# A change to a kernel

A Trainium2 kernel in raw Bass. Each change is traced through the code before it is run; then its result is given, and at the end why.

## The inputs

From the reference program:

~~~python
D_MODEL = 1024
BATCH = 1
SEQ = 256
DEPTH = 1
DEC_BATCH = 1
DEC_SEQ = 512
PAST_LEN = 128
MIX_WIDTH = D_MODEL
HG_HEADS = 4
HG_KEY_DIM = 128
HG_VAL_DIM = (MIX_WIDTH // 2) // HG_HEADS
HG_FWIDTH = HG_HEADS * HG_KEY_DIM
HG_WIDTH = HG_HEADS * HG_VAL_DIM
HG_CHUNK = 64
DA_HEADS = 4
DA_QK_DIM = 64
DA_VAL_DIM = 2 * DA_QK_DIM
DA_QK_WIDTH = DA_HEADS * 2 * DA_QK_DIM
DA_WIDTH = DA_HEADS * DA_VAL_DIM
ROT_DIM = DA_QK_DIM // 4
ROPE_THETA = 500000.0
Q_BLOCK = 128
N_EXPERTS = 16
CAPACITY_FACTOR = 2
D_FF = 2816
NORM_EPS = 1e-6
IN_WIDTHS = (HG_FWIDTH, HG_FWIDTH, HG_FWIDTH, HG_WIDTH, HG_WIDTH, DA_QK_WIDTH, DA_QK_WIDTH, DA_WIDTH)
IN_WIDTH = HG_FWIDTH * 3 + HG_WIDTH * 2 + DA_QK_WIDTH * 2 + DA_WIDTH
kernel_name = "hymba_hgrn2_diffattn_ec_moe_encoder"
_drawn_inputs = setup_inputs
def setup_inputs(seed: int = 0) -> dict:
    key = jax.random.key(seed)
    ks = jax.random.split(key, 20)
    def nrm(k, shape, scale):
        return jax.random.normal(k, shape, jnp.float32) * scale
    def gain(k, shape):
        return 1.0 + 0.02 * jax.random.normal(k, shape, jnp.float32)
    return {
        "x_prompt": nrm(ks[0], (BATCH, SEQ, D_MODEL), 1.0),
        "x_sample": nrm(ks[1], (DEC_BATCH, DEC_SEQ, D_MODEL), 1.0),
        "norm1_w": gain(ks[2], (DEPTH, D_MODEL)),
        "w_in": nrm(ks[3], (DEPTH, D_MODEL, IN_WIDTH), D_MODEL ** -0.5),
        "hg_lb_fwd": nrm(ks[4], (DEPTH + 1, HG_FWIDTH), 0.1),
        "hg_lb_bwd": nrm(ks[5], (DEPTH + 1, HG_FWIDTH), 0.1),
        "hg_norm_w": gain(ks[6], (DEPTH, HG_VAL_DIM)),
        "q_norm_w": gain(ks[7], (DEPTH, DA_QK_DIM)),
        "k_norm_w": gain(ks[8], (DEPTH, DA_QK_DIM)),
        "lambda_q1": nrm(ks[9], (DEPTH, DA_QK_DIM), 0.1),
        "lambda_k1": nrm(ks[10], (DEPTH, DA_QK_DIM), 0.1),
        "lambda_q2": nrm(ks[11], (DEPTH, DA_QK_DIM), 0.1),
        "lambda_k2": nrm(ks[12], (DEPTH, DA_QK_DIM), 0.1),
        "subln_w": gain(ks[13], (DEPTH, DA_VAL_DIM)),
        "w_out": nrm(ks[14], (DEPTH, MIX_WIDTH, D_MODEL), MIX_WIDTH ** -0.5),
        "norm2_w": gain(ks[15], (DEPTH, D_MODEL)),
        "router_w": nrm(ks[16], (DEPTH, D_MODEL, N_EXPERTS), D_MODEL ** -0.5),
        "w1": nrm(ks[17], (DEPTH, N_EXPERTS, D_MODEL, D_FF), D_MODEL ** -0.5),
        "w3": nrm(ks[18], (DEPTH, N_EXPERTS, D_MODEL, D_FF), D_MODEL ** -0.5),
        "w2": nrm(ks[19], (DEPTH, N_EXPERTS, D_FF, D_MODEL), D_FF ** -0.5),
    }
def setup_inputs(seed=0):
    import zlib
    import numpy as np
    out = dict(_drawn_inputs(seed))
    spreads = {}
    factors = {'hg_lb_fwd': 8.0,
     'hg_lb_bwd': 8.0,
     'hg_norm_w': 4.407,
     'q_norm_w': 3.783,
     'k_norm_w': 4.399,
     'lambda_q1': 5.688,
     'lambda_k1': 8.0,
     'subln_w': 3.867,
     'norm2_w': 4.108,
     'lambda_q2': 7.163,
     'lambda_k2': 8.0}
    for name, (base, spread) in spreads.items():
        noise = np.random.default_rng([zlib.crc32(name.encode()), seed]).standard_normal(out[name].shape)
        drawn = base * np.exp(spread * noise) if base else spread * noise
        out[name] = __import__('jax').numpy.asarray(drawn.astype(out[name].dtype))
    for name, factor in factors.items():
        out[name] = (out[name] * factor).astype(out[name].dtype)
    return out
~~~

## The kernel

This version passes the check below. Parts that the changes do not touch are left out, as marked.

~~~python
from contextlib import ExitStack
import numpy as np
import concourse.bass as bass
from concourse import mybir
F32 = mybir.dt.float32
F32R = mybir.dt.float32r
U32 = mybir.dt.uint32
U8 = mybir.dt.uint8
ALU = mybir.AluOpType
ACT = mybir.ActivationFunctionType
AX = mybir.AxisListType
P = 128
D = 1024
KT = D // P
PROMPT, SAMPLE = 256, 512
T = PROMPT + SAMPLE
TILES = T // P
PROMPT_TILES = PROMPT // P
HEADS = 4
# ... lines 20 to 27 left out
SAMPLE_TILES = 4
# ... lines 29 to 36 left out
HG_PIECES = (6, 7)
LEVELS = [64, 32, 16, 8, 4, 2, 1]
NL = len(LEVELS)
STEPS = 1 + NL
GROUP = 2
PREPS = [(step, g * GROUP + i) for g in range(HEADS // GROUP) for step in range(STEPS + 1) for i in range(GROUP)]
LUS = [u for u in PREPS if u[0] < STEPS]
KEY_BUFS = 3
SPARSE = 8
PREP_AT = [3 * (i + 1) for i in range(SPARSE)] + [26 + i * 34 // 28 for i in range(len(PREPS) - SPARSE)]
LU_AT = [PREP_AT[PREPS.index(u)] for u in LUS]
PRODUCTS = {2: 0, 4: 384, 8: 576, 16: 672, 32: 720, 64: 744}
STAGES = 4
STATE_UNITS = [(0, 0), (1, 1), (0, 2), (1, 5), (0, 3), (1, 4), (0, 4), (1, 3)]
ATT_UNITS = TILES * HEADS
GLA_AT = 1
OUT_AT = 11
WO_EARLY = 5
WO_AT = 10
WO_LATE_AT = {18: 5, 20: 6, 22: 7}
NORM_AT = 20
# ... lines 58 to 63 stand in the diff
GROUPS = [(0, SAMPLE_TILES), (SAMPLE_TILES, TILES)]
FF = 2816
FT = FF // P
CAP_P, CAP_S = 2 * PROMPT // EXPERTS, 2 * SAMPLE // EXPERTS
CAPS = [CAP_S, CAP_P]
WIDTHS = [SAMPLE, PROMPT]
SAMPLE_ROUNDS = CAP_S // 8
ROUNDS_DURING = 6
SLOTS = CAP_P + CAP_S
BLOCK_W = [1024, 1024, 768]
BLOCK_AT = [0, 1024, 2048]
BLOCK_KT = [[3, 3, 2], [3, 3, 2], [4, 4]]
NB = len(BLOCK_W)
UP = [(b, m, sum(BLOCK_KT[b][:i]), n) for b in range(NB) for m in range(2) for i, n in enumerate(BLOCK_KT[b])]
W2_KT = [3, 2, 3, 3, 3, 2, 3, 3]
W2_AT = [sum(W2_KT[:j]) for j in range(len(W2_KT))]
CHUNKS = len(UP) + len(W2_KT)
FIRST = {(b, m): min(c for c, u in enumerate(UP) if u[:2] == (b, m)) for b in range(NB) for m in range(2)}
LAST = {(b, m): max(c for c, u in enumerate(UP) if u[:2] == (b, m)) for b in range(NB) for m in range(2)}
RING = 6
SPLIT = 3
EARLY = 2
CHUNK = 3 * D
# ... lines 87 to 90 left out
def build(nc, x, norm1, w_in, lbf, lbb, hgw, qw, kw, lams, subw, w_out, norm2, rw, w1, w3, w2,
# ... lines 92 to 95 left out
    def sem(name):
        return perm.enter_context(nc.semaphore(name))
# ... lines 98 to 121 left out
    neg_max = sb(perm, "neg_max", [P, ATT_UNITS, 2])
    exp_sum = sb(perm, "exp_sum", [P, ATT_UNITS, 2])
    exp_r = sb(perm, "exp_r", [P, ATT_UNITS, 2])
# ... lines 125 to 132 left out
    x_in = sb(first, "x_in", [P, TILES, D])
    x_scaled = sb(first, "x_scaled", [P, TILES, D])
    norm1_bc = sb(first, "norm1_bc", [P, D])
# ... lines 136 to 138 left out
    mixed = sb(mixed_stack, "mixed", [P, TILES, D])
# ... lines 140 to 147 left out
    before = ExitStack()
# ... lines 149 to 169 left out
    wo_raw = [sb(att, f"wo_raw{i}", [P, D], side="right") for i in range(2)]
    sq_o = sb(att, "sq_o", [P, D], side="right")
# ... lines 172 to 176 left out
    woh, wol = [None] * KT, [None] * KT
    def w_out_parts(ks):
        for k in ks:
            woh[k] = sb(outp, f"wo_high{k}", [P, D], F32R)
        for k in ks:
            wol[k] = sb(outp, f"wo_low{k}", [P, D], F32R)
    w_out_parts(range(4))
    hg = [sb(outp, f"hg{i}", [P, HW]) for i in range(2)]
    w_out_parts(range(WO_EARLY, KT))
    x_again = [sb(outp, f"x_again{i}", [P, D]) for i in range(2)]
# ... lines 187 to 189 left out
    w_out_parts(range(4, WO_EARLY))
    xtt += [sb(outp, "h_t1", [P, KT, P])]
    norm2_bc = sb(outp, "norm2_bc", [P, D])
# ... lines 193 to 211 left out
    xe = sb(moe, "xe", [SLOTS, D])
    xeh = sb(moe, "xe_high", [P, KT, SLOTS], F32R)
    xel = sb(moe, "xe_low", [P, KT, SLOTS], F32R)
    y_sb = sb(moe, "y_rows", [SLOTS, D])
# ... lines 216 to 218 left out
    pair = [perm.enter_context(nc.psum_tensor(f"pair{i}", [P, 1024], F32)) for i in range(4)]
    PA, PB, PC, PD = pair
# ... lines 221 to 270 left out
    kd_t = sem("kdec_transposed")
    kd_ev = sem("kdec_evacuated")
    u_mm = sem("update_mm")
    s_done = sem("state_done")
    sc_mm = sem("scores_mm")
    mx_done = sem("score_max")
    ex_done = sem("score_exp")
    pd_v = sem("probs_v")
    pd_rdy = sem("probs_ready")
    pt_mm = sem("probs_transposed")
    pt_ev = sem("probs_t_evacuated")
    pv_mm = sem("pv_mm")
    ao_ev = sem("attention_out")
    go_mm = sem("gla_mm")
    go_ev = sem("gla_out")
    o_sq = sem("out_squares")
    o_red = sem("out_squares_used")
    g_sq = sem("gla_squares")
    g_red = sem("gla_squares_used")
    o_std = sem("out_std")
    o_v = sem("out_v")
    o_eps = sem("out_eps_squares")
    wo_in = [sem(f"wo_in{i}") for i in range(2)]
    woh_done = sem("wo_high_done")
    wol_done = sem("wo_low_done")
    xa_in = [sem(f"x_again_in{i}") for i in range(2)]
    hg_in = [sem(f"hg_in{i}") for i in range(2)]
    mix_v = sem("mix_v")
    mix_rdy = sem("mix_ready")
    mt_mm = sem("mix_transposed")
    mth_done = sem("mix_high_done")
    mtl_done = sem("mix_low_done")
    wo_mm = sem("wo_mm")
    h_done = sem("h_done")
    h_sq = sem("h_squares")
    h_out = [sem(f"h_out{t}") for t in range(TILES)]
    h_mean = sem("h_mean_squares")
    h_std = sem("h_std")
    h_rstd = sem("h_rstd")
    rw_done = sem("router_w_scaled")
    xt_done = sem("xt_done")
    xt_out = sem("xt_out")
    ht_mm = sem("h_transposed")
    ht_a = sem("h_t_first_half_evacuated")
    ht_v = sem("h_t_second_half_evacuated")
    lg_mm = sem("logits_mm")
    lg_ev = sem("logits_evacuated")
    rt_v = sem("router_v")
    rt_exp = sem("router_exp")
# ... lines 320 to 331 left out
    hid_done = sem("hid_done")
    t_mm = sem("t_mm")
    th_done = sem("t_high_done")
    tl_done = sem("t_low_done")
    xe_in = sem("xe_in")
    y_half = sem("y_first_half")
    y_ev = sem("y_evacuated")
    y_out = sem("y_scattered")
    y_free = sem("y_rows_free")
    NCONST = 5
    def tile(t):
        return slice(t * P, (t + 1) * P)
    def mixes_to(i):
        return sum(1 for step, _ in LUS[:i + 1] if step > 0)
    def products_to(i):
        step, h = PREPS[i]
        return sum(1 for s, _ in PREPS[:PREPS.index((step - 1, h)) + 1] if 1 <= s < STEPS)
    def across(buf, h, m, t=None):
        at = buf[:, h, 0, :]
        t0, n = (0, T) if t is None else (t * P, P)
        return bass.AP(at.tensor, at.offset + t0, [list(at.ap[0]), [2 * m, n // (2 * m)], [T + m, 2], [1, m]])
    def split_slot_free(hc):
        old = hc - 2
        return (fm_mm, 2 * old + 2) if old < FM_PIECES else (tm_mm, TILES * (old - FM_PIECES + 1))
    def scores_of(a):
        return pair[a % 2]
    KDEC, GLA = PC[:, 0:512], PC[:, 512:1024]
    PV, PT = PD[:, 0:512], PD[:, 512:1024]
    LOGITS = PC[:, 512:512 + EXPERTS]
    def mix_bank():
        return PC[:, :].rearrange("p (k n) -> p k n", k=KT)
    def h_bank(half):
        return PD[:, half * 512:(half + 1) * 512].rearrange("p (k n) -> p k n", k=4)
    def chunk_view(buf, c):
        k, n = (UP[c][3], BLOCK_W[UP[c][0]]) if c < len(UP) else (W2_KT[c - len(UP)], D)
        return buf[:, 0:k * n].rearrange("p (k n) -> p k n", k=k)
    def chunk_size(c):
        return UP[c][3] * BLOCK_W[UP[c][0]] if c < len(UP) else W2_KT[c - len(UP)] * D
    def load_piece(sp, hc):
        c0 = COLUMNS[hc] * HC
        sp.dma_start(raw_w[:, :, :], w_in[:, c0:c0 + HC].rearrange("(k p) n -> p k n", p=P)).then_inc(w_in_sem[hc % 2], 16)
    def load_heads(sp, g):
        c0 = (PROMPT, 0)[g]
        for h in range(HEADS):
            for dst, row in ((kt_[g][h], HEADS + h), (qt[g][h], h)):
                sp.dma_start(dst[:, :], qk_d[row * P:(row + 1) * P, c0:c0 + WIDTHS[g]]).then_inc(qkt_in[g], 16)
    def load_values(sp, g):
        t0, t1 = ((2, TILES), (0, 2))[g]
        sp.dma_start(av[:, t0:t1, :], tm_d[t0 * P:t1 * P, 4 * HW:5 * HW].rearrange("(t p) n -> p t n", p=P)).then_inc(av_in[g], 16)
    def load_chunk(sp, e, c, ahead=0):
        if c < len(UP):
            b, m, k0, n = UP[c]
            src = (w1, w3)[m].rearrange("e d n -> (e d) n")[bass.ds(e * D + (ahead * D + k0 * P), n * P),
# ... lines 385 to 392 left out
    def _(sp):
        with nc.allow_non_contiguous_dma(reason="small constants in a transposed layout"):
            for i, t in enumerate(ORDER):
# ... lines 396 to 399 left out
                if i == SAMPLE_TILES - 1:
# ... lines 401 to 425 left out
                        sp.wait_ge(qk_out[i], 16 * len(range(i, QK_HALVES, QK_BUFS)))
                    load_heads(sp, 0)
                if QK_UNITS <= n < TM_UNITS:
                    m = n - QK_UNITS
                    c0 = (COLUMNS[FM_PIECES + n // TILES] - FM_PIECES) * HC
                    sp.wait_ge(stage_full, m + 1)
                    sp.dma_start(tm_d[tile(n % TILES), c0:c0 + HC], stage[m % STAGES][:, :]).then_inc(stage_out[m % STAGES], 16)
                if n >= 8 and (n - 8) % 3 == 0 and (n - 8) // 3 < QK_HALVES:
                    q = (n - 8) // 3
                    piece, half = divmod(q, 2)
                    rows = qk_d[bass.ds((piece // 2 * HEADS + piece % 2 * 2) * P, 2 * P), half * 3 * P:(half + 1) * 3 * P]
                    sp.wait_ge(qk_ev, q + 1)
                    sp.dma_start(rows.rearrange("(j p) n -> p j n", p=P),
                                 qk_raw[q % QK_BUFS][:, :, :].rearrange("p t n -> p (t n)").rearrange("p (j n) -> p j n", j=2)
                                 ).then_inc(qk_out[q % QK_BUFS], 16)
            sp.wait_ge(tm_mm, TM_UNITS)
            sp.dma_start(v_tm[:, :, :], tm_d[:, 0:HW].rearrange("(t p) n -> p t n", p=P)).then_inc(v_in, 16)
            for i in range(STAGES):
                sp.wait_ge(stage_out[i], 16 * ((TM_UNITS - QK_UNITS) // STAGES))
            load_values(sp, 0)
            load_heads(sp, 1)
            load_values(sp, 1)
            def load_w_out(k):
                if k >= 2:
                    sp.wait_ge(wol_done, k - 1)
                sp.dma_start(wo_raw[k % 2][:, :], w_out[tile(k), :]).then_inc(wo_in[k % 2], 16)
            load_w_out(0)
            load_w_out(1)
            sp.wait_ge(kd_t, len(STATE_UNITS))
            for i in range(2):
                sp.dma_start(hg[i][:, :], tm_d[tile(ORDER[i]), HW:2 * HW]).then_inc(hg_in[i], 16)
            for k in range(2, WO_EARLY + 1):
                load_w_out(k)
            sp.wait_ge(go_mm, TILES)
            for i in range(2):
                sp.dma_start(x_again[i][:, :], x[tile(ORDER[i]), :]).then_inc(xa_in[i], 16)
            for k in range(WO_EARLY + 1, KT):
                load_w_out(k)
            sp.wait_ge(sc_mm, ATT_UNITS)
            sp.dma_start(norm2_bc[:, :], norm2.partition_broadcast(P)).then_inc(norm2_in, 16)
            sp.dma_start(rw_sb[:, :, :], rw.rearrange("(k p) e -> p k e", p=P)).then_inc(norm2_in, 16)
            with nc.allow_non_contiguous_dma(reason="one vector in a transposed layout"):
                sp.dma_start(norm2_t[:, :], norm2.rearrange("(k p) -> p k", p=P)).then_inc(norm2_in, 16)
            def load_hg(t):
                sp.wait_ge(mix_rdy, t - 1)
                sp.dma_start(hg[t % 2][:, :], tm_d[tile(ORDER[t]), HW:2 * HW]).then_inc(hg_in[t % 2], 16)
            load_hg(2)
            for t in range(TILES):
                if t + 3 < TILES:
# ... lines 475 to 478 left out
                sp.dma_start(out[tile(ORDER[t]), :], mixed[:, t, :]).then_inc(h_out[t], 16)
                if t + 2 < TILES:
                    sp.dma_start(x_again[t % 2][:, :], x[tile(ORDER[t + 2]), :]).then_inc(xa_in[t % 2], 16)
                if t >= 1:
                    sp.wait_ge(xt_done, t)
                    sp.dma_start(xt_d[tile(ORDER[t - 1]), :], mixed[:, t - 1, :]).then_inc(xt_out, 16)
            sp.wait_ge(xt_done, TILES)
            sp.dma_start(xt_d[tile(ORDER[TILES - 1]), :], mixed[:, TILES - 1, :]).then_inc(xt_out, 16)
# ... lines 487 to 500 left out
    def _(pe):
# ... lines 502 to 513 left out
        def feature_major(u, part):
            hc = u // 2
            d0, d1, x0, x1, tiles = ((0, SAMPLE, PROMPT, T, SAMPLE_TILES), (512, 512 + PROMPT, 0, PROMPT, TILES))[part]
            cols = slice((u % 2) * P, (u % 2 + 1) * P)
# ... lines 518 to 527 left out
            for k in range(KT):
                mm = split_mm(pair[u % 2][:, d0:d1], wh[hc % 2][:, k, cols], wl[hc % 2][:, k, cols],
# ... lines 530 to 535 left out
        for i in range(SAMPLE_TILES):
            transpose_x(i)
            keep_clock(PB, FIRST_FILL.get(i, 0))
        for u in range(2):
            feature_major(u, 0)
            if u == 0:
                transpose_x(SAMPLE_TILES)
                transpose_x(SAMPLE_TILES + 1)
# ... lines 544 to 612 left out
        def hgrn_out(i):
            t = ORDER[i]
            if i >= 1:
                pe.wait_ge(go_ev, i)
# ... lines 617 to 628 left out
        def scores(a):
            i, h = divmod(a, HEADS)
            n = KEY_TILES[i] * P
            g = 0 if i < SAMPLE_TILES else 1
# ... lines 633 to 638 left out
            for c in range(2):
                rows = slice(c * QK_DIM, (c + 1) * QK_DIM)
# ... lines 641 to 652 left out
        def values(a):
# ... lines 654 to 657 left out
            if a == SAMPLE_TILES * HEADS:
                pe.wait_ge(av_in[1], 16)
            if h == 0 and i >= 1:
                pe.wait_ge(ao_ev, i)
# ... lines 662 to 665 left out
        def transpose_mix(t):
            pe.wait_ge(mix_rdy, t + 1)
            if t == 0:
                pe.wait_ge(go_ev, TILES)
# ... lines 670 to 673 left out
            for k in range(KT):
                mm = pe.transpose(PC[:, tile(k)], mixed[:, t, tile(k)], ident[:, :])
            mm.then_inc(mt_mm, 1)
        def transpose_h(t):
            pe.wait_ge(h_done, t + 1)
            if t == 0:
                pe.wait_ge(pt_ev, ATT_UNITS)
                pe.wait_ge(ao_ev, TILES)
# ... lines 682 to 684 left out
            if t == SAMPLE_TILES:
                pe.wait_ge(top_v[0], 1)
            for k in range(KT):
                mm = pe.transpose(PD[:, tile(k)], mixed[:, t, tile(k)], ident[:, :])
# ... lines 689 to 691 left out
            pe.wait_ge(ht_v, t + 1)
            pe.wait_ge(mtl_done, min(t + 2, TILES))
            if t == 0:
                pe.wait_ge(rw_done, 1)
            else:
                pe.wait_ge(lg_ev, t)
            for k in range(KT):
                mm = pe.matmul(LOGITS, xtt[t % 2][:, k, :], rw_sb[:, k, :], start=k == 0, stop=k == KT - 1)
            mm.then_inc(lg_mm, 1)
        def transpose_affinity(g):
            t0, t1 = GROUPS[g]
            pe.wait_ge(rt_ready, g + 1)
            for t in range(t0, t1):
                mm = pe.transpose(PD[0:EXPERTS, tile(t - t0)], aff[:, t, :], ident[:, :])
            mm.then_inc(rt_t, 1)
        def w_out_step(t, k):
            if k == 0:
                if t == 0:
                    pe.wait_ge(ex_done, ATT_UNITS)
                    keep_clock(PB, 10)
                pe.wait_ge(mtl_done, t + 1)
                if t >= 2:
                    pe.wait_ge(h_sq, t - 1)
            if t == 0:
                pe.wait_ge(wol_done, k + 1)
            if t >= 1 and k == 1:
                transpose_h(t - 1)
            if t >= 1 and k == 3:
                logits(t - 1)
            if t + 1 < TILES and k == 5:
                transpose_mix(t + 1)
            if t == SAMPLE_TILES and k == 6:
                transpose_affinity(0)
            for half in range(2):
                cols = slice(half * 512, (half + 1) * 512)
                mm = split_mm(pair[t % 2][:, cols], mth[t % 2][:, k, :], mtl[t % 2][:, k, :],
                              woh[k][:, cols], wol[k][:, cols], k == 0, k == KT - 1)
            if k == KT - 1:
                mm.then_inc(wo_mm, 1)
        for a in range(ATT_UNITS + 3):
            if a < ATT_UNITS:
                scores(a)
            if 0 <= a - GLA_AT < len(STATE_UNITS):
                transpose_kdec(a - GLA_AT)
            if 2 <= a < ATT_UNITS + 2:
                transpose_probs(a - 2)
            if 0 <= a - GLA_AT - 1 < len(STATE_UNITS):
                updates(a - GLA_AT - 1)
            if 0 <= a - OUT_AT < TILES:
                hgrn_out(a - OUT_AT)
# ... lines 742 to 776 left out
        def expert(e, last):
            for c in range(CHUNKS):
                pe.wait_ge(cl_done, e * CHUNKS + (c + 1))
                hi, lo = chunk_view(ch[c % SPLIT], c), chunk_view(cl[c % SPLIT], c)
                if c < len(UP):
# ... lines 782 to 788 left out
                    for k in range(n):
                        for c0 in range(0, BLOCK_W[b], 512):
                            cols = slice(c0, min(c0 + 512, BLOCK_W[b]))
                            mm = split_mm((PA, PB)[m][0:SLOTS, cols], xeh[:, k0 + k, :], xel[:, k0 + k, :],
                                          hi[:, k, cols], lo[:, k, cols], k0 + k == 0, k0 + k == KT - 1)
                else:
# ... lines 795 to 805 left out
                    for k, half in order:
                        kk = W2_AT[j] + k
                        cols = slice(half * 512, (half + 1) * 512)
                        mm = split_mm(PD[0:SLOTS, cols], hid_h[:, kk, :], hid_l[:, kk, :],
                                      hi[:, k, cols], lo[:, k, cols], kk == 0, kk == FT - 1)
# ... lines 811 to 829 left out
    def _(act):
# ... lines 831 to 835 left out
        def squares(i):
            t = ORDER[i]
            act.wait_ge(x_tile_in[t], 16)
            act.activation(x_scaled[:, t, :], x_in[:, t, :], ACT.Square, accum_out=stat1[:, i:i + 1]).then_inc(x_sq, 1)
# ... lines 840 to 881 left out
        def evacuate_projection(n):
            act.wait_ge(tm_mm, n + 1)
            src = PC[:, (n % 2) * 512:(n % 2) * 512 + HC]
            if n < QK_UNITS:
# ... lines 886 to 891 left out
                act.activation(sq[n % 2][:, :], src, ACT.Square).then_inc(sq_full, 1)
# ... lines 893 to 902 left out
        def qk_root(q):
            piece, half = divmod(q, 2)
            own = (slice(None), slice(3 * half, 3 * half + 3), slice(4 * piece, 4 * piece + 4))
# ... lines 906 to 915 left out
            m = 1 << (step - 1)
            act.wait_ge(prep_done, PREPS.index(LUS[i]) + 1)
            if i >= KEY_BUFS:
                act.wait_ge(lu_mm, i - KEY_BUFS + 1)
            act.activation(key_mix[i % KEY_BUFS][:, :].rearrange("p (b s m) -> p b s m", s=2, m=m),
                           across(keys, h, m), ACT.Copy).then_inc(key_mixed, 1)
        for n in range(TM_UNITS):
            if n >= TILES and n % TILES == 0 and FM_PIECES + 1 + n // TILES < PIECES:
                high_part(FM_PIECES + 1 + n // TILES)
            if n in LU_AT:
                mix_keys(LU_AT.index(n))
            evacuate_projection(n)
            if n >= 4 and (n - 4) % 3 == 0 and (n - 4) // 3 < QK_HALVES:
                qk_root((n - 4) // 3)
            if n >= 7 and (n - 7) % 3 == 0 and (n - 7) // 3 < QK_HALVES:
                evacuate_qk((n - 7) // 3)
        def evac_kdec(w):
            act.wait_ge(kd_t, w + 1)
            if w >= KDEC_BUFS:
                act.wait_ge(u_mm, w - KDEC_BUFS + 1)
            act.activation(kdec_tm[w % KDEC_BUFS][:, :], KDEC, ACT.Copy).then_inc(kd_ev, 1)
# ... lines 937 to 947 stand in the diff
            n = KEY_TILES[a // HEADS] * P
            act.wait_ge(mx_done, a + 1)
            if a >= PROBS:
                act.wait_ge(pt_mm, a - PROBS + 1)
            for c in range(2):
                ins = act.activation(probs[a % PROBS][:, c, 0:n], scores_of(a)[:, c * 512:c * 512 + n], ACT.Exp,
                                     bias=neg_max[:, a, c:c + 1], accum_out=exp_sum[:, a, c:c + 1])
            ins.then_inc(ex_done, 1)
        def evac_probs(a):
            n = KEY_TILES[a // HEADS] * P
            act.wait_ge(pt_mm, a + 1)
            if a >= 2:
                act.wait_ge(pv_mm, a - 1)
            act.activation(probs_t[a % 2][:, 0:n], PT[:, 0:n], ACT.Copy).then_inc(pt_ev, 1)
        def w_out_high(k):
            act.wait_ge(wo_in[k % 2], 16 * (k // 2 + 1))
            act.wait_ge(kd_t, len(STATE_UNITS))
            act.activation(woh[k][:, :], wo_raw[k % 2][:, :], ACT.Copy).then_inc(woh_done, 1)
        def mix_high(t):
            act.wait_ge(mt_mm, t + 1)
            if t >= 2:
                act.wait_ge(wo_mm, t - 1)
            for i in range(2):
                ins = act.activation(mth[t % 2][:, 4 * i:4 * i + 4, :], mix_bank()[:, 4 * i:4 * i + 4, :], ACT.Copy,
                                     scale=norm_w[:, i:i + 1])
            ins.then_inc(mth_done, 1)
        for a in range(ATT_UNITS + 4):
# ... lines 975 to 982 stand in the diff
                evac_probs(a - 2)
            if 0 <= a - GLA_AT < len(STATE_UNITS):
                evac_kdec(a - GLA_AT)
            if 0 <= a - OUT_AT < TILES:
                evac_gla(a - OUT_AT)
            if 0 <= a - WO_AT < WO_EARLY:
                w_out_high(a - WO_AT)
            if a in WO_LATE_AT:
                act.wait_ge(go_mm, TILES)
                w_out_high(WO_LATE_AT[a])
            if a == MIX_AT + 1:
                mix_high(0)
            if a == NORM_AT:
                act.wait_ge(o_v, 1)
                act.activation(head_rstd[:, 0:4, :], head_ss[:, 0:4, :], ACT.Sqrt).then_inc(o_std, 1)
        act.wait_ge(o_v, 3)
        act.activation(head_rstd[:, 4:6, :], head_ss[:, 4:6, :], ACT.Sqrt).then_inc(o_std, 1)
        def h_squares(t):
            act.wait_ge(h_done, t + 1)
            act.activation(pair[t % 2][:, :], mixed[:, t, :], ACT.Square, accum_out=stat2[:, t:t + 1]).then_inc(h_sq, 1)
        def h_first_half(t):
# ... lines 1004 to 1007 left out
        def h_both_halves(t):
            act.wait_ge(ht_mm, t + 1)
            act.wait_ge(lg_mm, t - 1)
            for half, done in enumerate((ht_a, ht_v)):
                act.activation(xtt[t % 2][:, 4 * half:4 * half + 4, :], h_bank(half), ACT.Copy).then_inc(done, 1)
# ... lines 1013 to 1025 left out
        for t in range(TILES):
            h_squares(t)
            if t in (SAMPLE_TILES - 1, SAMPLE_TILES):
# ... lines 1029 to 1032 left out
            if t in (SAMPLE_TILES - 1, TILES - 1):
                exp_table()
            logits(t)
            if t == SAMPLE_TILES - 1:
# ... lines 1037 to 1050 left out
        def expert(e, last):
            for cc in range(2, CHUNKS + 2):
# ... lines 1053 to 1068 left out
                if c == CHUNKS - 1:
# ... lines 1070 to 1074 left out
                    for half in range(2):
                        cols = slice(half * 512, (half + 1) * 512)
                        if last and half == 1:
                            act.wait_ge(used, e * CHUNKS + (CHUNKS + SPLIT))
                        ins = act.activation(y_sb[:, cols], PD[0:SLOTS, cols], ACT.Copy, scale=gates[:, bass.ds(e, 1)])
                        if last or half == 1:
                            ins.then_inc(y_ev, 1)
# ... lines 1082 to 1092 left out
    def _(dve):
        def low_part(hc):
            dve.wait_ge(wh_done, hc + 1)
            dve.tensor_tensor(wl[hc % 2][:, :, :], raw_w[:, :, :], wh[hc % 2][:, :, :].bitcast(F32),
                              ALU.subtract).then_inc(wl_done, 1)
        def mean_and_rstd(g):
            two = slice(2 * g, 2 * g + 2)
            dve.wait_ge(x_sq, 2 * g + 2)
            dve.tensor_scalar(stat1[:, two], stat1[:, two], 1.0 / D, EPS, ALU.mult, ALU.add).then_inc(x_mean, 1)
# ... lines 1102 to 1104 left out
        def scale(i):
            t = ORDER[i]
            dve.scalar_tensor_tensor(out=x_scaled[:, t, :], in0=x_in[:, t, :], scalar=rstd1[:, i:i + 1],
                                     in1=norm1_bc[:, :], op0=ALU.mult, op1=ALU.mult).then_inc(xs_ready, 1)
        def x_low(i):
            dve.wait_ge(xh_done, i + 1)
            dve.tensor_tensor(xlo[:, :, tile(ORDER[i])], pair[2 + i % 2][:, :].rearrange("p (k n) -> p k n", k=KT),
                              xh[:, :, tile(ORDER[i])].bitcast(F32), ALU.subtract).then_inc(xl_done, 1)
# ... lines 1113 to 1132 left out
        for i in range(2):
            dve.tensor_tensor(lam_p[:, i, :], lam4[:, 2 * i, :], lam4[:, 2 * i + 1, :], ALU.mult).then_inc(setup_v, 1)
# ... lines 1135 to 1138 left out
        for r in range(2):
            ins = dve.tensor_tensor(lb_raw[:, :, r, :], lb_raw[:, :, r, :], lb_max[:, :, :], ALU.subtract)
        ins.then_inc(setup_v, 1)
        dve.wait_ge(setup_a, 2)
        dve.tensor_tensor(neg_lam[:, :], lam_s[:, 1:2], lam_s[:, 0:1], ALU.subtract).then_inc(setup_v, 1)
# ... lines 1144 to 1147 left out
        dve.tensor_scalar(qk_w[:, 0, :], qk_w[:, 0, :], QK_DIM ** -0.5, None, ALU.mult).then_inc(setup_v, 1)
        dve.wait_ge(setup_v, 10)
        dve.tensor_tensor(lb[:, :, :], lb_raw[:, :, 0, :], lb_max[:, :, :], ALU.mult).then_inc(setup_v, 1)
        dve.wait_ge(setup_v, 11)
        dve.tensor_scalar(one_minus_lb[:, :, :], lb[:, :, :], -1.0, 1.0, ALU.mult, ALU.add).then_inc(setup_v, 1)
        dve.wait_ge(setup_v, 12)
        dve.wait_ge(x_t, TILES)
        for u in range(FM_UNITS):
# ... lines 1156 to 1158 left out
            if u < HEADS:
                for d0, d1, p0 in ((PROMPT, T, 0), (0, PROMPT, 512)):
                    ins = dve.scalar_tensor_tensor(out=q_fm[:, u, d0:d1], in0=pair[u % 2][:, p0:p0 + d1 - d0],
                                                   scalar=float(P) ** -0.5, in1=q_sig[u % 2][:, d0:d1],
                                                   op0=ALU.mult, op1=ALU.mult)
                ins.then_inc(q_done, 1)
            else:
# ... lines 1166 to 1168 left out
                dve.tensor_scalar(forget, forget, one_minus_lb[:, d, h:h + 1], lb[:, d, h:h + 1],
                                  ALU.mult, ALU.add).then_inc(f_done, 1)
                dve.wait_ge(f_done, hd + 1)
                dve.tensor_scalar(keys[:, h, d, :], forget, -1.0, 1.0, ALU.mult, ALU.add).then_inc(k_done, 1)
# ... lines 1173 to 1180 left out
        def double_products(h, m):
# ... lines 1182 to 1184 left out
            dve.tensor_tensor(dst, v[:, :, :, 0], v[:, :, :, 1], ALU.mult).then_inc(prod_done, 1)
        def widen_keys(h, m):
            first, second = blocks(keys[:, h, 0, :], m)[0], blocks(keys[:, h, 1, :], m)[1]
            dve.tensor_tensor(first, first, block_products(h, 1, m)[1], ALU.mult)
            return dve.tensor_tensor(second, second, block_products(h, 0, m)[0], ALU.mult)
        def widen_queries(h, m):
# ... lines 1191 to 1194 left out
            return dve.tensor_tensor(own, own, factor, ALU.mult)
        def prepare(i):
# ... lines 1197 to 1201 left out
            if step == 0:
# ... lines 1203 to 1206 left out
                ins = dve.tensor_tensor(key_mix[lu % KEY_BUFS][:, :], keys[:, h, 0, :], keys[:, h, 1, :], ALU.add)
            elif step == 1:
                dve.wait_ge(f_done, 8)
                ins = widen_keys(h, 1)
            elif step == 2:
                q_even, q_odd = blocks(q_fm[:, h, :], 1)
                b_odd, f_even = blocks(gate[:, h, 0, :], 1)[1], blocks(gate[:, h, 1, :], 1)[0]
                dve.tensor_tensor(b_odd, b_odd, q_odd, ALU.mult)
                dve.tensor_tensor(f_even, f_even, q_even, ALU.mult)
                g, q = gate[:, h, 0, :], q_fm[:, h, :]
                f = products[:, h % GROUP, 0, :]
                ins = dve.tensor_tensor(bass.AP(g.tensor, g.offset, [list(g.ap[0]), [T + 1, 2], [2, T // 2]]),
                                        bass.AP(q.tensor, q.offset, [list(q.ap[0]), [1, 2], [2, T // 2]]),
                                        bass.AP(f.tensor, f.offset + PRODUCTS[2], [list(f.ap[0]), [T, 2], [1, T // 2]]),
                                        ALU.mult)
            else:
                m = 1 << (step - 2)
                widen_keys(h, m)
                ins = widen_queries(h, m)
            ins.then_inc(prep_done, 1)
            if 1 <= step < STEPS:
                double_products(h, 1 << (step - 1))
        def merge(i):
# ... lines 1230 to 1235 left out
            if step == 0:
                mask = ident[:, :].unsqueeze(1).unsqueeze(1).to_broadcast([P, 2, 3, P])
                ins = dve.tensor_tensor(dst, src, mask, ALU.mult)
            else:
                mask = masks[:, NL - step, :].unsqueeze(1).unsqueeze(1).to_broadcast([P, 2, 3, P])
                ins = dve.copy_predicated(dst, mask, src)
            ins.then_inc(lu_ev, 1)
# ... lines 1243 to 1247 left out
        def qk_slice(q):
            piece, half = divmod(q, 2)
            return slice(3 * half, 3 * half + 3), slice(4 * piece, 4 * piece + 4)
        def qk_mean(q):
            t, g = qk_slice(q)
            dve.wait_ge(sq_used, 3 * q + 3)
            dve.tensor_scalar(qk_ss[:, t, g], qk_ss[:, t, g], 1.0 / QK_DIM, EPS, ALU.mult, ALU.add).then_inc(qk_ms, 1)
        def qk_norm(q):
# ... lines 1256 to 1260 left out
            dve.tensor_tensor(rows, rows, qk_rstd[:, t, g].unsqueeze(3).to_broadcast([P, 3, 4, QK_DIM]), ALU.mult).then_inc(qk_v, 1)
            dve.wait_ge(qk_v, 4 * q + 2)
            flat = qk_raw[q % QK_BUFS][:, :, :].rearrange("p t (g n) -> p (t g) n", n=QK_DIM)
            dve.tensor_tensor(flat, flat, qk_w[:, q // 4, :].unsqueeze(1).to_broadcast([P, 12, QK_DIM]), ALU.mult).then_inc(qk_v, 1)
# ... lines 1265 to 1268 left out
            for r, (a, b) in enumerate(((x1, c_b), (x2, s_b), (x2, c_b), (x1, s_b))):
                ins = dve.tensor_tensor(rope_t[:, r, :, :, :], a, b, ALU.mult)
            ins.then_inc(qk_v, 1)
            dve.wait_ge(qk_v, 4 * q + 4)
            dve.tensor_tensor(x1, rope_t[:, 0, :, :, :], rope_t[:, 1, :, :, :], ALU.subtract)
            dve.tensor_tensor(x2, rope_t[:, 2, :, :, :], rope_t[:, 3, :, :, :], ALU.add).then_inc(qk_rdy, 1)
        dve.wait_ge(head_norms_in, 32)
        dve.tensor_scalar(norm_w[:, 1:2], norm_w[:, 1:2], 1.0 - LAM_INIT, None, ALU.mult)
# ... lines 1277 to 1292 left out
        def state(w):
# ... lines 1294 to 1303 left out
            for h in range(HEADS):
                ins = dve.scalar_tensor_tensor(out=states[:, w, tile(h)], in0=states[:, old, tile(h)],
                                               scalar=chunk_decay[:, h, 1 - d, t:t + 1], in1=src[:, tile(h)],
                                               op0=ALU.mult, op1=ALU.add)
            ins.then_inc(s_done, 1)
# ... lines 1309 to 1313 left out
        def difference(a):
# ... lines 1315 to 1318 left out
            dve.scalar_tensor_tensor(out=exp_r[:, a, 1:2], in0=exp_sum[:, a, 0:1], scalar=neg_lam[:, 0:1],
                                     in1=exp_r[:, a, 0:1], op0=ALU.mult, op1=ALU.mult).then_inc(pd_v, 1)
            dve.wait_ge(pd_v, 2 * a + 2)
            dve.scalar_tensor_tensor(out=probs[a % PROBS][:, 0, 0:n], in0=probs[a % PROBS][:, 1, 0:n], scalar=exp_r[:, a, 1:2],
                                     in1=probs[a % PROBS][:, 0, 0:n], op0=ALU.mult, op1=ALU.add).then_inc(pd_rdy, 1)
        def mean_squares(group):
            tiles = (slice(0, 4), slice(4, 6))[group]
            n = tiles.stop - tiles.start
            sums = exp_sum[:, tiles.start * HEADS:tiles.stop * HEADS, 0].rearrange("p (t h) -> p t h", h=HEADS)
            dve.wait_ge(o_red, tiles.stop)
            dve.wait_ge(g_red, tiles.stop)
            dve.scalar_tensor_tensor(out=eps_sq[:, tiles, :], in0=sums, scalar=EPS, in1=sums,
                                     op0=ALU.mult, op1=ALU.mult).then_inc(o_eps, 1)
            dve.tensor_scalar(head_ss[:, tiles, 0:4], head_ss[:, tiles, 0:4], 1.0 / P, EPS, ALU.mult, ALU.add)
            dve.wait_ge(o_eps, group + 1)
            dve.scalar_tensor_tensor(out=head_ss[:, tiles, 4:8], in0=head_ss[:, tiles, 4:8], scalar=1.0 / P,
                                     in1=eps_sq[:, tiles, :], op0=ALU.mult, op1=ALU.add).then_inc(o_v, 1)
        def reciprocal_std(tiles, group):
            dve.wait_ge(o_std, group + 1)
            dve.reciprocal(head_rstd[:, tiles, :], head_rstd[:, tiles, :]).then_inc(o_v, 1)
            dve.wait_ge(o_v, 2 * group + 2)
        def mix(t):
            dve.wait_ge(hg_in[t % 2], 16 * (t // 2 + 1))
            for h in range(HEADS):
                dve.scalar_tensor_tensor(out=mixed[:, t, tile(h)], in0=mixed[:, t, tile(h)], scalar=head_rstd[:, t, h:h + 1],
                                         in1=hg[t % 2][:, tile(h)], op0=ALU.mult, op1=ALU.mult)
            o = mixed[:, t, 512:1024].rearrange("p (g n) -> p g n", n=P)
            dve.tensor_tensor(o, o, head_rstd[:, t, 4:8].unsqueeze(2).to_broadcast([P, 4, P]), ALU.mult).then_inc(mix_rdy, 1)
        def mix_low(t):
            dve.wait_ge(mth_done, t + 1)
            for i in range(2):
                own = slice(4 * i, 4 * i + 4)
                ins = dve.scalar_tensor_tensor(out=mtl[t % 2][:, own, :], in0=mix_bank()[:, own, :], scalar=norm_w[:, i:i + 1],
                                               in1=mth[t % 2][:, own, :].bitcast(F32), op0=ALU.mult, op1=ALU.subtract)
            ins.then_inc(mtl_done, 1)
        def w_out_low(k):
            dve.wait_ge(woh_done, k + 1)
            dve.tensor_tensor(wol[k][:, :], wo_raw[k % 2][:, :], woh[k][:, :].bitcast(F32), ALU.subtract).then_inc(wol_done, 1)
        def attention_reduce(i):
            dve.wait_ge(o_sq, i + 1)
            dve.tensor_reduce(head_ss[:, i, 4:8], sq_o[:, 512:1024].rearrange("p (g n) -> p g n", n=P),
                              AX.X, ALU.add).then_inc(o_red, 1)
        for a in range(ATT_UNITS + 4):
            if a < ATT_UNITS:
                score_max(a)
            if 1 <= a <= ATT_UNITS:
                difference(a - 1)
            if 0 <= a - GLA_AT - 1 < len(STATE_UNITS):
                state(a - GLA_AT - 1)
            if 0 <= a - OUT_AT - 2 < TILES:
                i = a - OUT_AT - 2
                dve.wait_ge(g_sq, i + 1)
                dve.tensor_reduce(head_ss[:, i, 0:4], sq_o[:, 0:512].rearrange("p (g n) -> p g n", n=P),
                                  AX.X, ALU.add).then_inc(g_red, 1)
            if a >= 2 * HEADS and a % HEADS == 0:
                attention_reduce(a // HEADS - 2)
            if a == NORM_AT:
                mean_squares(0)
            if a == NORM_AT + 1:
                reciprocal_std(slice(0, 4), 0)
                mix(0)
            if a == NORM_AT + 2:
                mix(1)
            if a == WO_LOW_AT:
                w_out_low(WO_EARLY)
            if a == MIX_AT + 1:
                mix_low(0)
                w_out_low(WO_EARLY + 1)
                w_out_low(WO_EARLY + 2)
        attention_reduce(TILES - 1)
        mean_squares(1)
        reciprocal_std(slice(4, 6), 1)
        dve.wait_ge(norm2_in, 48)
        dve.tensor_tensor(rw_sb[:, :, :], rw_sb[:, :, :], norm2_t[:, :].unsqueeze(2).to_broadcast([P, KT, EXPERTS]),
                          ALU.mult).then_inc(rw_done, 1)
        dve.memset(slot_gate[:, :], 0.0)
        dve.memset(slot_token[1][:, :], 0.0).then_inc(slots_v, 1)
        def residual(t):
            dve.wait_ge(wo_mm, t + 1)
            dve.wait_ge(xa_in[t % 2], 16 * (t // 2 + 1))
            dve.tensor_tensor(mixed[:, t, :], pair[t % 2][:, :], x_again[t % 2][:, :], ALU.add).then_inc(h_done, 1)
# ... lines 1400 to 1404 left out
        def h_mean_square(t):
            dve.wait_ge(h_sq, t + 1)
            dve.tensor_scalar(stat2[:, t:t + 1], stat2[:, t:t + 1], 1.0 / D, EPS, ALU.mult, ALU.add).then_inc(h_mean, 1)
# ... lines 1408 to 1410 left out
        def moe_rows(t):
# ... lines 1412 to 1414 left out
            dve.scalar_tensor_tensor(out=mixed[:, t, :], in0=mixed[:, t, :], scalar=rstd2[:, t:t + 1],
                                     in1=norm2_bc[:, :], op0=ALU.mult, op1=ALU.mult).then_inc(xt_done, 1)
        def router_logits(g):
# ... lines 1418 to 1422 left out
            dve.tensor_tensor(own, own, lmax[:, t0:t1].unsqueeze(2).to_broadcast([P, t1 - t0, EXPERTS]),
                              ALU.subtract).then_inc(rt_v, 1)
            dve.wait_ge(rt_v, 7 * g + 2)
            dve.wait_ge(h_rstd, t1)
            dve.tensor_tensor(own, own, rstd2[:, t0:t1].unsqueeze(2).to_broadcast([P, t1 - t0, EXPERTS]),
                              ALU.mult).then_inc(rt_v, 1)
        def router_affinity(g):
# ... lines 1430 to 1435 left out
            dve.tensor_tensor(aff[:, t0:t1, :], lexp[:, t0:t1, :],
                              lsum[:, t0:t1].unsqueeze(2).to_broadcast([P, t1 - t0, EXPERTS]), ALU.mult).then_inc(rt_ready, 1)
# ... lines 1438 to 1444 left out
        def top_tokens(g, r):
            cols = slice(8 * r, 8 * r + 8)
            dve.wait_ge(top_v[g], 3 * r + 2)
            dve.max_index(top_i[g][:, cols], top[g][:, cols], aff_t[g][r % 2][:, :]).then_inc(top_v[g], 1)
            dve.match_replace(aff_t[g][(r + 1) % 2][:, :], top[g][:, cols], aff_t[g][r % 2][:, :], -2.0).then_inc(top_v[g], 1)
# ... lines 1450 to 1454 left out
        for t in range(SAMPLE_TILES):
            residual(t)
            if t < SAMPLE_TILES - 1:
# ... lines 1458 to 1460 left out
            if t == SAMPLE_TILES - 1:
# ... lines 1462 to 1468 left out
        t = SAMPLE_TILES
# ... lines 1470 to 1507 left out
        for half in range(2):
            for rows, col in ((slice(0, CAP_S), 0), (slice(CAP_S, SLOTS), 16)):
                ins = dve.tensor_scalar(token_last[rows, half:half + 1], PB[rows, col + EXPERTS - 1:col + EXPERTS],
                                        2.0, float(half), ALU.mult, ALU.add)
        ins.then_inc(route_done, 1)
        TB = (PC[:, 0:512], PC[:, 512:1024])
        def rows_low(j, value):
            dve.wait_ge(th_done, value)
            dve.tensor_tensor(xel[:, 4 * j:4 * j + 4, :], TB[j][:, 0:4 * SLOTS].rearrange("p (k n) -> p k n", k=4),
                              xeh[:, 4 * j:4 * j + 4, :].bitcast(F32), ALU.subtract).then_inc(tl_done, 1)
        def chunk_low(e, c):
            n = chunk_size(c % CHUNKS)
            dve.wait_ge(ch_done, e * CHUNKS + (c + 1))
            dve.tensor_tensor(cl[c % SPLIT][:, 0:n], ring[c % RING][:, 0:n], ch[c % SPLIT][:, 0:n].bitcast(F32),
                              ALU.subtract).then_inc(cl_done, 1)
        def expert(e, last):
            for cc in range(2, CHUNKS + 2):
# ... lines 1525 to 1527 left out
                if c < len(UP) and c == LAST[UP[c][0], 1]:
# ... lines 1529 to 1532 left out
                    dve.tensor_tensor(own, PB[0:SLOTS, 0:BLOCK_W[b]], own, ALU.mult).then_inc(hid_done, 1)
                if c in HID_AT:
                    b, g = HID_AT[c]
                    k0, n = HALVES[b][g]
                    dve.wait_ge(th_done, e * T_PER_EXPERT + (3 + 2 * b + g))
                    dve.tensor_tensor(hid_l[:, k0:k0 + n, :], TB[g][:, 0:n * SLOTS].rearrange("p (k n) -> p k n", k=n),
                                      hid_h[:, k0:k0 + n, :].bitcast(F32), ALU.subtract).then_inc(tl_done, 1)
                if not last and c in XE_AT:
                    rows_low(XE_AT[c], e * T_PER_EXPERT + (3 + 2 * NB + XE_AT[c]))
        dve.wait_ge(early_low, 1)
        dve.sem_inc(cl_done, 1)
        dve.wait_ge(route_done, 4)
        dve.sem_inc(hid_done, 1)
        rows_low(0, 1)
        rows_low(1, 2)
        chunk_low(0, 1)
        with dve.Fori(0, EXPERTS - 1) as e:
            expert(e, False)
        expert(EXPERTS - 1, True)
    @block.gpsimd
    def _(pool):
        def gather(e):
# ... lines 1555 to 1580 stand in the diff
        pool.wait_ge(route_done, 2)
        pool.sem_inc(y_free, 1)
        pool.wait_ge(xt_out, 16 * TILES)
        gather(0)
        for e in range(EXPERTS):
            if e + 1 < EXPERTS:
                pool.wait_ge(t_mm, e * T_PER_EXPERT + 2)
                gather(e + 1)
            pool.wait_ge(y_ev, e + 2)
            if e + 1 < EXPERTS:
                pool.indirect_dma_start(out=out, out_offset=bass.IndirectOffsetOnAxis(ap=token[:, e:e + 1], axis=0),
                                        in_=y_sb[:, :], in_offset=None, bounds_check=T - 1,
                                        compute_op=ALU.add).then_inc(y_out, 16)
                pool.wait_ge(y_out, 16 * (e + 1))
                pool.sem_inc(y_free, 1)
        halves = out.rearrange("t (s n) -> (t s) n", s=2)
        pool.wait_ge(route_done, 4)
        for half in range(2):
            cols = slice(half * 512, (half + 1) * 512)
            pool.wait_ge(y_ev, EXPERTS + 1 + half)
            pool.indirect_dma_start(out=halves, out_offset=bass.IndirectOffsetOnAxis(ap=token_last[:, half:half + 1], axis=0),
                                    in_=y_sb[:, cols], in_offset=None, bounds_check=2 * T - 1,
# ... lines 1603 to 1617 left out
def kernel(**inputs):
# ... lines 1619 to 1637 left out
    out = nc.dram_tensor("y", (T, D), F32, kind="ExternalOutput").ap()
    tm_d = nc.dram_tensor("projected", (T, 5 * HW), F32).ap()
    qk_d = nc.dram_tensor("queries_and_keys", (2 * HEADS * P, T), F32).ap()
    xt_d = nc.dram_tensor("moe_rows", (T, D), F32).ap()
# ... lines 1642 to 1644 left out
~~~

## The check

Each version is built for the chip and then run in the instruction-level simulator with its race detector on. The run must end, and the outputs must be finite and agree with the reference within bounds. A version can fail by a data race, a semaphore race, a deadlock, NaN or inf, wrong values, a read of memory that it has not written, or a refusal by the build. The simulator fills memory that was never written with NaN and refuses most reads of bytes that still belong to an earlier tile.

## Change 1, to the kernel above

~~~diff
--- before.py
+++ after.py
@@ -58,6 +58,7 @@
 MIX_AT = 24
 FIRST_FILL = {1: 10, 3: 7}
 WO_LOW_AT = 19
+WO_PARTS = 4
 PROBS = 3
 KDEC_BUFS = 2
 EXPERTS = 16
@@ -937,11 +938,16 @@
         def evac_gla(i):
             act.wait_ge(go_mm, i + 1)
             act.activation(mixed[:, i, 0:512], GLA, ACT.Copy).then_inc(go_ev, 1)
+            if i >= 1:
+                act.wait_ge(g_red, i)
+            act.wait_ge(go_ev, i + 1)
+            act.activation(sq_o[:, 0:512], mixed[:, i, 0:512], ACT.Square).then_inc(g_sq, 1)
         def evac_attention(i):
             act.wait_ge(pv_mm, HEADS * (i + 1))
             act.activation(mixed[:, i, 512:1024], PV, ACT.Copy).then_inc(ao_ev, 1)
         def attention_squares(i):
-            act.wait_ge(o_red, i)
+            if i >= 1:
+                act.wait_ge(o_red, i)
             act.wait_ge(ao_ev, i + 1)
             act.activation(sq_o[:, 512:1024], mixed[:, i, 512:1024], ACT.Square).then_inc(o_sq, 1)
         def exponentials(a):
@@ -975,8 +981,7 @@
             done = (a - 3) // HEADS - 1 if a >= HEADS + 3 and (a - 3) % HEADS == 0 else None
             if done is not None:
                 evac_attention(done)
-                if done >= SAMPLE_TILES - 1:
-                    attention_squares(done)
+                attention_squares(done)
             if a < ATT_UNITS:
                 exponentials(a)
             if 2 <= a < ATT_UNITS + 2:
@@ -1555,26 +1560,14 @@
             pool.indirect_dma_start(out=xe[:, :], out_offset=None, in_=xt_d,
                                     in_offset=bass.IndirectOffsetOnAxis(ap=token[:, e:e + 1], axis=0),
                                     bounds_check=T - 1).then_inc(xe_in, 16)
-        def gla_squares(i):
-            pool.wait_ge(go_ev, i + 1)
-            if i >= 1:
-                pool.wait_ge(g_red, i)
-            pool.tensor_tensor(sq_o[:, 0:512], mixed[:, i, 0:512], mixed[:, i, 0:512], ALU.mult).then_inc(g_sq, 1)
-        def attention_squares(i):
-            pool.wait_ge(ao_ev, i + 1)
-            if i >= 1:
-                pool.wait_ge(o_red, i)
-            pool.tensor_tensor(sq_o[:, 512:1024], mixed[:, i, 512:1024], mixed[:, i, 512:1024], ALU.mult).then_inc(o_sq, 1)
         def w_out_low(k):
             pool.wait_ge(woh_done, k + 1)
-            pool.tensor_tensor(wol[k][:, :], wo_raw[k % 2][:, :], woh[k][:, :].bitcast(F32), ALU.subtract).then_inc(wol_done, 1)
-        for a in range(ATT_UNITS + 4):
-            if 0 <= a - OUT_AT < TILES:
-                gla_squares(a - OUT_AT)
-            if 0 <= a - WO_AT < WO_EARLY:
-                w_out_low(a - WO_AT)
-            if a >= HEADS + 3 and (a - 3) % HEADS == 0 and (a - 3) // HEADS < SAMPLE_TILES:
-                attention_squares((a - 3) // HEADS - 1)
+            for i in range(WO_PARTS):
+                cols = slice(i * D // WO_PARTS, (i + 1) * D // WO_PARTS)
+                ins = pool.tensor_tensor(wol[k][:, cols], wo_raw[k % 2][:, cols], woh[k][:, cols].bitcast(F32), ALU.subtract)
+            ins.then_inc(wol_done, 1)
+        for k in range(WO_EARLY):
+            w_out_low(k)
         n = chunk_size(0)
         pool.wait_ge(ch_done, 1)
         pool.tensor_tensor(cl[0][:, 0:n], ring[0][:, 0:n], ch[0][:, 0:n].bitcast(F32), ALU.subtract).then_inc(early_low, 1)
~~~

### Trace

1. The hunks in order.
 - A constant `WO_PARTS = 4` is added.
 - ACT `evac_gla(i)` gains a wait on `g_red`, a wait on `go_ev`, and a Square of `mixed[:, i, 0:512]` into `sq_o[:, 0:512]`, incrementing `g_sq`.
 - ACT `attention_squares(i)` waits on `o_red` only for i >= 1.
 - The ACT loop calls `attention_squares(done)` for every `done`, not only from 3.
 - Pool loses `gla_squares`, `attention_squares` and its 28-trip loop. `w_out_low(k)` is cut into four column parts with one `wol_done` increment, and k = 0..4 run back to back.

2. Shapes and legality. With D = 1024 the parts are columns 0:256, 256:512, 512:768 and 768:1024, which cover the row. Operands stay in SBUF with the same dtypes. ACT Square from SBUF to SBUF is already used. No allocation changes.

3. Does the single increment on the last of four Pool parts cover all four? Each Q7 core serves its own 16 partitions and starts an instruction after finishing its share of the one before, as the Trainium skill's GPSIMD Engine Reference states. Completion needs all eight cores. When the last part completes, the earlier three are complete. No part reads another's output.

4. Does ACT read `mixed` before its own copy lands? `act.wait_ge(go_ev, i + 1)` closes that for the GLA half. `act.wait_ge(ao_ev, i + 1)` does so for the attention half.

5. Reuse of `sq_o[:, 0:512]`. Square i overwrites what DVE reduces for i-1.
 - For i = 0 there is no earlier reader.
 - For i = 1 the wait is `g_red >= 1`, and for i = 5 it is `g_red >= 5`.
 - DVE's reduce of i-1 increments `g_red` to i, so the overwrite is ordered. The attention half does the same with `o_red`.

6. Can ACT and DVE now block each other? ACT at a = 11+i waits for `g_red >= i`, produced in DVE trip 12+i.
 - That DVE trip first runs `score_max(12+i)` and `difference(11+i)`. The latter needs `exponentials(11+i)`, which ACT issues earlier in the same trip, ahead of `evac_gla`.
 - PE reaches `scores(12+i)` after `hgrn_out(i)`, which needs `go_ev >= i`, already given. Its probability transposes need evacuations that ACT also issues before `evac_gla`.
 - At i = 5: ACT trip 16 waits for `g_red` 5 from DVE trip 17, which needs exponentials up to 16. These are already issued.
 No cycle appears in the printed lines.

7. Attention squares. `done` is 0, 1, 2, 3, 4, 5 at a = 7, 11, 15, 19, 23, 27. At a = 11 the wait is `o_red >= 1`, from DVE trip 8. At a = 27 it is `o_red >= 5`, from DVE trip 24, which needs `o_sq >= 5` from ACT trip 23. These counts are met without a cycle.

8. Waits removed from Pool ahead of `w_out_low(k)`. Formerly `gla_squares(k-1)` preceded it, with `go_ev >= k` and `g_red >= k-1`. Now it has only `woh_done >= k+1`. ACT runs `w_out_high(k)` at a = 10+k, after `evac_gla(k-1)`, which waits for exactly those values. For k = 1, ACT has also passed `ao_ev >= 2`. The removed ordering toward Pool is therefore inherited through `woh_done`, and early writes to `wol[k]` are no less protected.

9. The other direction: what did completion of Pool's removed instructions tell other engines? `g_sq` was incremented by Pool. In the old loop, `w_out_low(4)` ran at a = 14, then `gla_squares(4)` at 15 and `gla_squares(5)` at 16. DVE waited for `g_sq >= 5` at trip 17 and `g_sq >= 6` at trip 18. It therefore knew that Pool's `w_out_low(4)`, with its `wol_done` increment, had finished before its own `w_out_low(WO_EARLY)` at `WO_LOW_AT` = 19. Now `g_sq` comes from ACT and says nothing about Pool's `w_out_low(4)`.

10. Is another order left between Pool's k = 4 and DVE's k = 5, both of which increment `wol_done`?
 - DVE k = 5 waits for `woh_done >= 6`.
 - ACT's `w_out_high(5)` at a = 18 waits for `go_mm >= 6`, the `kd_t` count and `wo_in[1] >= 48`.
 - SP's load of k = 5 does `sp.wait_ge(wol_done, k - 1)`, that is >= 4, which covers Pool k = 0..3 only.
 - Pool k = 4 waits for `woh_done >= 5`, which makes it a successor of ACT trip 14 and a predecessor of nothing on this path.
 - PE's `wol_done` waits come in `w_out_step`, after the attention scores. The printed DVE functions in the loop wait on no Pool semaphore.
 So the two increments are unordered.

11. Who waits on the ambiguous value? SP's `load_w_out(6)` does `wait_ge(wol_done, 5)`. The value 5 can be 0..3 plus Pool's k = 4, or 0..3 plus DVE's k = 5. With the second, the DMA into `wo_raw[0]` may start while Pool still reads `wo_raw[0]` for k = 4.

12. Would the usual timing hide it? Pool's k = 4 becomes ready after ACT trip 14 and DVE's k = 5 is issued in trip 19, so Pool normally finishes first and the bytes are right. The wait can still be met by different increments, and no semaphore forbids the other order. The data hazard on `wo_raw[0]` needs the rare order, whereas the unordered increments exist on every schedule.

13. Pool's early chunk. Its `cl[0]` work waits for `ch_done >= 1`, whose increment stands in omitted lines, so nothing is concluded there.

14. Weighing. Shapes, deadlock, same-engine reads and `sq_o` reuse close. The fault is the lost edge from Pool to DVE that `g_sq` carried. It leaves `wol_done` with increments from two engines in no fixed order while SP waits for 5. The forecast is a semaphore race, with the data race on `wo_raw[0]` as its rarer consequence.

Verdict before the run: it fails with a semaphore race (chance of passing: 10 in 100).

### Result

The version failed with a semaphore race.

~~~text
SemaphoreRace: DVE (I-7198) increments semaphore 188:wo_low_done from 5 to 6 and is not ordered after SP (I-237)'s wait for it >= 5, which can be met by Pool (I-7762) (incremented it to 5) and also by this update: on hardware the wait may pass after either.
~~~

## Trying a fix

Steps 9 to 11 found this fault: DVE's `w_out_low(WO_EARLY)` makes the 5 to 6 update of `wo_low_done`, unordered against SP's wait for 5, which Pool's k = 4 met. A wait in DVE's `w_out_low` must restore the Pool-to-DVE order that `g_sq` gave.

~~~diff
--- before.py
+++ after.py
@@ -1359,4 +1359,5 @@
         def w_out_low(k):
             dve.wait_ge(woh_done, k + 1)
+            dve.wait_ge(wol_done, k)
             dve.tensor_tensor(wol[k][:, :], wo_raw[k % 2][:, :], woh[k][:, :].bitcast(F32), ALU.subtract).then_inc(wol_done, 1)
         def attention_reduce(i):
~~~

For k = 5 DVE waits for exactly Pool's five increments, so its own update follows all that SP's wait counted. Pool's k = 4 needs ACT trip 14 and its weights, neither of which needs DVE trip 19, so no cycle appears. For k = 6 and 7 the added counts are DVE's own earlier updates. The remaining risk is another edge that the removed Pool squares carried through left-out lines. Chance of passing: 88 in 100.

The patched version passed the check.

The pass confirms that ordering DVE's update of `wol_done` after Pool's five removes the reported race; the patched version was not run on a chip. The patch cures the fault and keeps every hunk of the change. It gives up the freedom of DVE's k = 5, which reads `wo_raw[1]`, to overtake Pool's k = 4, an overlap that the kernel before the change did not have either. No further place needs mending.

## Why change 1 failed

The rule comes from the message and from how a wait for at least a count works: an increment that the wait did not count but that can also meet it must be ordered after the wait or after the increments that it counted. DVE's k = 5 was ordered after neither.

Before the change, `g_sq` was not the only protection. Pool's `attention_squares(2)` also followed `w_out_low(4)`, and DVE waited for `o_sq` 3 in trip 16.

A chip could be harmed if Pool lagged: the k = 6 DMA would overwrite `wo_raw[0]` while Pool's k = 4 reads it. Not run; usual timing likely hides it.

The trace in hindsight. Steps 9 to 11 decided it, and the message confirms the SP wait and both incrementing engines. Steps 9 and 14 are incomplete: they credit `g_sq` alone, while Pool's third attention squares, in trip 15, gave DVE the same knowledge through `o_sq`. The message names only SP's wait. The patched version passes with all the squares still on ACT, which agrees with steps 4 to 7 as far as the simulator goes. Step 13 rested on left-out lines and claimed nothing.

To carry over. When work moves off an engine, list the semaphores it incremented and ask which later waits used them to know that engine's neighbouring work was done. Check this first for any semaphore that two engines increment.
